# A change to a kernel

A Trainium2 kernel in raw Bass. Each change is traced through the code before it is run; then its result is given, and at the end why.

## The inputs

From the reference program:

~~~python
D_MODEL = 1024
BATCH = 1
SEQ = 256
DEPTH = 1
CHUNK = 64
N_META = 16
Q_BLOCK = 128
EPS = 1e-6
GLA_HEADS = 4
GLA_DK = 64
GLA_DV = 128
GLA_GATE_RANK = 16
GLA_TAU = 16.0
GLA_QK = GLA_HEADS * GLA_DK
GLA_VW = GLA_HEADS * GLA_DV
MLA_HEADS = 4
MLA_Q_RANK = 256
MLA_KV_RANK = 128
MLA_NOPE = 128
MLA_ROPE = 64
MLA_V = 128
MLA_OUT = MLA_HEADS * MLA_V
ROPE_BASE = 10000.0
D_MIX = GLA_VW + MLA_OUT
IN_WIDTHS = (GLA_QK, GLA_QK, GLA_VW, GLA_VW, GLA_GATE_RANK, MLA_Q_RANK, MLA_KV_RANK, MLA_ROPE)
D_IN = sum(IN_WIDTHS)
N_GROUPS = 8
EXPERTS_PER_GROUP = 8
N_EXPERTS = N_GROUPS * EXPERTS_PER_GROUP
TOP_K = 2
D_EXPERT = 512
MOE_BLOCK = 128
DEPTH_2 = 2
N_MEM = 256
N_MIXERS = 2
D_MIX_2 = D_MODEL
XA_HEADS = 4
XA_HEAD_DIM = D_MODEL // 16
D_XA = XA_HEADS * XA_HEAD_DIM
D_TOK = D_MIX_2 - D_XA
CONV_WIDTH = 3
ML_HEADS = 4
ML_HEAD_DIM = D_TOK // ML_HEADS
ML_CHUNK = 64
QK_CONV_WIDTH = 4
D_FF = 256 * int(math.ceil(8 * D_MODEL / 3 / 256))
LN_EPS = 1e-5
def setup_inputs(seed=0):
    out = dict(first_inputs(seed))
    for name, value in second_inputs(seed + 1).items():
        if name != "x":
            out[name + "_2"] = value
    return out
def setup_inputs(seed=0):
    import zlib
    import numpy as np
    out = dict(_drawn_inputs(seed))
    spreads = {}
    factors = {'gla_out_norm': 17.936,
     'mla_q_norm': 5.203,
     'mla_kv_norm': 6.314,
     'router_group_b': 33.719,
     'router_expert_b': 21.985,
     'head_norm_g_2': 29.938,
     'gla_b_a': 3.688,
     'ffn_norm': 7.242}
    for name, (base, spread) in spreads.items():
        noise = np.random.default_rng([zlib.crc32(name.encode()), seed]).standard_normal(out[name].shape)
        drawn = base * np.exp(spread * noise) if base else spread * noise
        out[name] = __import__('jax').numpy.asarray(drawn.astype(out[name].dtype))
    for name, factor in factors.items():
        out[name] = (out[name] * factor).astype(out[name].dtype)
    return out
~~~

## The kernel

This version passes the check below. Parts that the changes do not touch are left out, as marked.

~~~python
import numpy as np
from contextlib import ExitStack
import concourse.bass as bass
from concourse import mybir
F32 = mybir.dt.float32
I32 = mybir.dt.int32
ALU = mybir.AluOpType
ACT = mybir.ActivationFunctionType
AX = mybir.AxisListType
P = 128
D = 1024
KD = D // P
S = 256
TT = S // P
META = 16
L = S + META
# ... lines 17 to 23 left out
MH, NOPE, ROPE, MV = 4, 128, 64, 128
# ... lines 25 to 31 left out
QUAD = P // SLOT
# ... lines 33 to 38 left out
SLOTS = 8
XCHUNKS = 3 * NE
XH, XD = 4, 64
NM = 256
# ... lines 43 to 45 left out
FC = 256
NFC = FF // FC
ALPHA = 4.0 ** 0.25
CW, QW = 3, 4
class Chain:
    def __init__(self, sem):
        self.sem, self.n = sem, 0
# ... lines 53 to 56 left out
    def mark(self, ins):
        self.n += 1
        ins.then_inc(self.sem, 1)
        return self.n
# ... lines 61 to 94 left out
class Front:
    def __init__(self, K, M, E, Y):
        self.K, self.M, self.E, self.Y, self.nc, self.ps, self.dram = K, M, E, Y, K.nc, K.ps, K.dram
        sem = K.sem
# ... lines 99 to 105 left out
    def sync(self, sp):
        K, M, Y, ld, dram = self.K, self.M, self.Y, self.ld, self.dram
# ... lines 108 to 124 left out
        for half in range(2):
            lo = half * ROPE
# ... lines 127 to 162 left out
    def tensor(self, pe):
        K, M, Y, ps, ld = self.K, self.M, self.Y, self.ps, self.ld
        uS = M.uT
        us = M.uT[:, :, META:L]
        def group(o, lhs, rhs):
            for k in range(KD):
                i = pe.matmul(o, lhs(k), rhs(k), start=(k == 0), stop=(k == KD - 1))
            return i
# ... lines 171 to 274 left out
        for n, (b, lo) in enumerate(((3, 0), (3, S), (0, 0), (0, S))):
# ... lines 276 to 285 left out
        def scores(qt, bank, n):
            for hh in range(MH):
                b, lo = bank(hh)
# ... lines 289 to 397 left out
        Y, ps = self.Y, self.ps
# ... lines 399 to 413 left out
        K, M, ps = self.K, self.M, self.ps
# ... lines 415 to 417 left out
        K, M, Y, ps, ld, dram = self.K, self.M, self.Y, self.ps, self.ld, self.dram
# ... lines 419 to 438 left out
        for dst, src in small:
# ... lines 440 to 540 left out
        K, ps = self.K, self.ps
# ... lines 542 to 549 left out
    def vector(self, v):
        K, M, ps, ld = self.K, self.M, self.ps, self.ld
# ... lines 552 to 635 left out
        def highest(n, src):
            v.wait_ge(self.mla, MLA["s0"] + n)
            c(v.tensor_reduce(M.mx[:, 2 * n:2 * n + 2], src, AX.X, ALU.max))
            v.tensor_scalar(M.mx[:, 2 * n:2 * n + 2], M.mx[:, 2 * n:2 * n + 2], -SCALE, None, ALU.mult).then_inc(self.v_mla, 1)
# ... lines 640 to 737 left out
        K, M = self.K, self.M
        at = [M.gtm[:, 0:2 * TT * NE // (RANKS - 1) + 1, :].rearrange("p e r -> p (e r)")[:, n * TT * NE:(n + 1) * TT * NE]
              .rearrange("p (t e) -> p t e", t=TT) for n in range(2)]
        for n, mark in enumerate((M.x1, M.x2)):
# ... lines 742 to 747 left out
        K, M, ps = self.K, self.M, self.ps
# ... lines 749 to 765 left out
        K, M, ps = self.K, self.M, self.ps
# ... lines 767 to 769 left out
        K, M = self.K, self.M
# ... lines 771 to 787 left out
        K.pc(g, g.affine_select(out=K.earlier[:, :], in_=K.ones[:, :], compare_op=ALU.is_gt, fill=0.0, base=0, pattern=[[1, P]],
                                channel_multiplier=-1))
# ... lines 790 to 823 left out
class Experts:
    def __init__(self, K, E, N, X, front):
        sem = K.sem
        self.front = front
        self.K, self.E, self.N, self.X, self.nc, self.ps = K, E, N, X, K.nc, K.ps
        self.spent = sem("e_spent")
# ... lines 830 to 846 left out
    def sync(self, sp):
        K, E = self.K, self.E
        src = [K.dram["expert_w_" + kind][0].rearrange("e (p k) n -> e p (k n)", p=P) for kind in ("gate", "up", "down")]
        for c in range(SLOTS, XCHUNKS):
            if c == 3 * QUAD * OVER_AT:
                used = self.over(sp)
# ... lines 853 to 864 left out
            dst = E.W[:, c % SLOTS, :]
# ... lines 866 to 879 left out
            else:
                sp.wait_ge(self.spent, c - SLOTS + 1)
                dst = dst.rearrange("p (e k n) -> p e k n", e=QUAD, k=2)
                for k in range(2):
                    sp.dma_start(dst[:, :, k, :], expert_chunk(K, c)[:, :, k, :]).then_inc(self.half[c % QUAD] if k else E.arrived[c % SLOTS], 16)
    def tensor(self, pe):
        K, E, N, ps = self.K, self.E, self.N, self.ps
        def gather(sem=None):
# ... lines 888 to 917 left out
        def out_of_slice(c, m, f2):
# ... lines 919 to 927 left out
            i.then_inc(self.spent, 1)
# ... lines 929 to 953 left out
        def wait_chunk(c):
            pe.wait_ge(E.arrived[c % SLOTS], 16 * (c // SLOTS + 1 + 2 * (c >= SLOTS)))
# ... lines 956 to 959 left out
        for q in range(QUADS):
# ... lines 961 to 964 left out
            into(0, at % SLOTS, q % 2, 2 * q + 1, first=(q == 0), within=(lambda: mixing(0)) if q == 0 else None).then_inc(self.spent, QUAD)
# ... lines 966 to 977 left out
            into(1, (at + QUAD) % SLOTS, q % 2, first=(q == 0)).then_inc(self.spent, QUAD)
# ... lines 979 to 981 left out
            if q < QUADS - 1:
                wait_four(at + 2 * QUAD)
                out_of((at + 2 * QUAD) % SLOTS).then_inc(self.spent, QUAD)
# ... lines 985 to 1002 left out
            if q == OVER_AT - 1:
                x = q % 2
                used = self.over(pe)
# ... lines 1006 to 1023 left out
    def scalar(self, a):
        K, E, N, ps, dram = self.K, self.E, self.N, self.ps, self.K.dram
# ... lines 1026 to 1031 left out
        for q in range(QUADS):
            at = 3 * QUAD * q
            a.wait_ge(self.spent, at + QUAD)
# ... lines 1035 to 1046 left out
            if q == 4:
                a.wait_ge(self.ln_mm, 1)
                a.activation(N.lnT[:, :], ps[:, 7, 0:170], ACT.Copy).then_inc(self.ln_out, 1)
            a.wait_ge(self.h_mm, q + 1)
            a.activation(E.hT[:, :, :], ps[:, 0, :].rearrange("p (f n) -> p f n", f=4), ACT.Copy).then_inc(self.h_out, 1)
# ... lines 1052 to 1055 left out
            a.wait_ge(self.spent, at + 3 * QUAD)
            a.activation(E.y[:, :], ps[:, 2:4, :].rearrange("p b n -> p (b n)"), ACT.Copy).then_inc(self.y_out, 1)
            if q == OVER_AT - 1:
                x = q % 2
                used = self.over(a)
                with a.Fori(0, OVER_QUADS) as o:
                    with a.If(used > o * QUAD):
# ... lines 1063 to 1067 left out
                        a.activation(E.hT[:, :, :], ps[:, 0, :].rearrange("p (f n) -> p f n", f=4), ACT.Copy).then_inc(self.o_h_out, 1)
                        a.wait_ge(self.o_done, o + 1)
                        a.wait_ge(self.o_mix_out, o + 1)
                        a.activation(E.y[:, :], ps[:, 2:4, :].rearrange("p b n -> p (b n)"), ACT.Copy).then_inc(self.o_y, 1)
    def last_tail(self, a):
        K, E, N, ps = self.K, self.E, self.N, self.ps
        for m in range(2):
            cols = slice(m * 512, (m + 1) * 512)
            a.wait_ge(self.spent, XCHUNKS - 2 + 2 * m)
            a.activation(E.y[:, cols], ps[:, 2 + m, :], ACT.Copy).then_inc(self.y_out, 1)
# ... lines 1078 to 1085 left out
    def vector(self, v):
        K, E, N, ps = self.K, self.E, self.N, self.ps
# ... lines 1088 to 1101 left out
        def choose(q):
# ... lines 1103 to 1118 left out
            v.tensor_tensor(E.mix[:, :, :], E.one[:, 0, :, :], E.one[:, 1, :, :], ALU.add).then_inc(self.mixed, 1)
# ... lines 1120 to 1127 left out
        for q in range(QUADS):
# ... lines 1129 to 1134 left out
            v.wait_ge(self.spent, at + 2 * QUAD)
# ... lines 1136 to 1148 left out
            if q == OVER_AT - 1:
                x = q % 2
                used = self.over(v)
# ... lines 1152 to 1170 left out
RING = 8
FPOS = 3 * NFC
AT_CONV = FPOS
AT_FFN = [0, FPOS + 14, 2 * FPOS + 14, 3 * FPOS + 31]
AT_LSTM = 3 * FPOS + 14
CHUNKS = 4 * FPOS + 31
SUMS = 5
TAIL = 3
# ... lines 1179 to 1184 stand in the diff
def sum_before(n, x):
    order = [(m, y) for m in range(4) for y in range(FPOS)]
    for m, y in reversed(order[:order.index((n, x))]):
        if sum_slot(m, y) == sum_slot(n, x):
            return m, y
def whole(K, M, E, N, X, Y, out):
    nc, ps, sem, dram, h = K.nc, K.ps, K.sem, K.dram, K.h
    names = ("spent", "used", "sum", "post", "hsum", "tx", "lone", "kept", "act", "hid", "bank", "mv", "root", "zn", "turned", "xt_v", "xt_a", "rows", "stored",
             "ld_lstm")
# ... lines 1194 to 1200 stand in the diff
    moe = Experts(K, E, N, X, front)
    W = X.ring
    wg = [dram["ffn_w_gate_2"][n // 2, n % 2].rearrange("(k p) n -> p k n", p=P) for n in range(4)]
# ... lines 1204 to 1210 left out
    OUT_K = [3, 0, 1, 2]
    E, QE = CW - 1, QW - 1
    SC = XD ** -0.5
    w8 = lambda i: W[:, i % RING, :].rearrange("p (k c) -> p k c", k=KD)
# ... lines 1215 to 1217 left out
    rowg = lambda j: dram["final_norm"] if j == 0 else dram["ln_g_2"][(j - 1) // 3, (j - 1) % 3]
    rowb = lambda j: dram["ln_b_2"][(j - 1) // 3, (j - 1) % 3]
    gT = lambda j, k: N.lnT[:, 8 * j + k:8 * j + k + 1]
# ... lines 1221 to 1226 stand in the diff
        @block.sync
        def _(sp):
            def load(i, dst, src):
                if i >= RING:
                    sp.wait_ge(s["spent"], i - RING + 1)
                elif i == 0:
                    sp.wait_ge(moe.spent, XCHUNKS - QUAD)
                sp.dma_start(dst, src).then_inc(arrived[i % RING], 16)
# ... lines 1235 to 1258 left out
            for t in range(TT):
                for m in range(2):
                    sp.wait_ge(s["rows"], 6 * TT + 2 * t + m + 1)
# ... lines 1262 to 1264 left out
        def _(pe):
# ... lines 1266 to 1281 left out
            def ffn(n, j):
                at, t0, t1 = AT_FFN[n], slice(0, P), slice(P, S)
                def product(c, p):
                    bank, lo = GU[p]
                    bank += 4 if c % 2 == 0 else 0
                    for which in range(2):
                        i = at + 2 * c + which
                        w, m = w8(i), N.sums[:, sum_slot(n, 2 * c + which), :, :].rearrange("p j (k f) -> p j k f", k=4)
                        for k in range(4):
                            a, b = {1: (w[:, k, 0:P], N.xT[:, k, t0]), 2: (w[:, 4 + k, 0:P], N.xT[:, 4 + k, t0]),
                                    3: (m[:, 3, k, :], N.xT[:, 4 + k, t1]), 4: (w[:, 4 + k, P:FC], N.xs[:, 3, k, :]),
                                    5: (m[:, 0, k, :], N.xs[:, 0, k, :]), 6: (m[:, 1, k, :], N.xs[:, 1, k, :]),
                                    7: (m[:, 2, k, :], N.xs[:, 2, k, :])}[p]
                            mm = pe.matmul(ps[:, bank, lo + which * P:lo + (which + 1) * P], a, b, start=(k == 0), stop=(k == 3))
                        if p == 1 and which:
                            mm.then_inc(s["lone"], 1)
                        if p == 6:
                            mm.then_inc(s["used"], 1)
                        if p == 4:
                            mm.then_inc(s["spent"], 1)
                def plain(c):
# ... lines 1303 to 1316 stand in the diff
                    w, m = w2(i), N.sums[:, sum_slot(n, 2 * NFC + c), :, :]
                    a, b = {1: (N.hT[:, c, 0, :], w[:, 0, 0:512]), 2: (N.hT[:, c, 2, :], w[:, 1, 0:512]),
                            3: (N.hs[:, q, 3, :], w[:, 1, 512:D]), 4: (N.hT[:, c, 3, :], m[:, 3, :]),
                            5: (N.hs[:, q, 0, :], m[:, 0, :]), 6: (N.hs[:, q, 1, :], m[:, 1, :]), 7: (N.hs[:, q, 2, :], m[:, 2, :])}[p]
                    mm = pe.matmul(ps[:, DB[p], :], a, b, start=(c == 0), stop=(c == NFC - 1))
                    if p == 4:
                        mm.then_inc(s["spent"], 1)
                    elif c == NFC - 1:
                        mm.then_inc(s["bank"], 1)
                def wait_down(c):
                    wait_chunk(pe, at + 2 * NFC + c)
                    pe.wait_ge(s["sum"], FPOS * n + 2 * NFC + c + 1)
# ... lines 1329 to 1338 left out
                mixed(0)
                mixed(1)
# ... lines 1341 to 1352 stand in the diff
                for c in range(2, NFC - TAIL):
                    wait_down(c)
# ... lines 1355 to 1365 left out
            def group(i, bank):
                wait_chunk(pe, i)
                for f2 in range(2):
                    for k in range(KD):
                        mm = pe.matmul(ps[:, bank, f2 * S:(f2 + 1) * S], w8(i)[:, k, f2 * P:(f2 + 1) * P], N.xT[:, k, :],
                                       start=(k == 0), stop=(k == KD - 1))
                mm.then_inc(s["spent"], 1)
            def tile_group(i, bank, t):
                if t == 0:
                    wait_chunk(pe, i)
                for f2 in range(2):
                    for k in range(KD):
                        mm = pe.matmul(ps[:, bank, f2 * S + t * P:f2 * S + (t + 1) * P], w8(i)[:, k, f2 * P:(f2 + 1) * P],
                                       N.xT[:, k, t * P:(t + 1) * P], start=(k == 0), stop=(k == KD - 1))
                return mm
            def scores(layer):
                pe.wait_ge(xs["qx"], layer + 1)
                for t in range(TT):
                    for pair in range(2):
                        for par in range(2):
                            rows = slice(64 * par, 64 * (par + 1))
                            mm = pe.matmul(ps[:, 4 + 2 * t + par, pair * NM:(pair + 1) * NM], X.qx[rows, pair, t * P:(t + 1) * P],
                                           K.memk[rows, layer, pair, :], start=True, stop=True)
                mm.then_inc(xs["xs_mm"], 1)
            def turn_p(layer):
                pe.wait_ge(xs["share"], layer + 1)
# ... lines 1392 to 1395 left out
                i.then_inc(xs["xt_mm"], 1)
            def attend(layer):
                pe.wait_ge(xs["xt_out"], layer + 1)
                for m2 in range(2):
                    for m in range(2):
                        for par in range(2):
                            hh, turned = 2 * m2 + par, 2 * par + m2
                            mm = pe.matmul(ps[XD * par:XD * (par + 1), 4, m2 * S:(m2 + 1) * S], K.memv[:, layer, m, hh * XD:(hh + 1) * XD],
                                           X.xpT[:, turned::XH, m, :], start=(m == 0), stop=(m == 1))
                mm.then_inc(xs["xy_mm"], 1)
            def out_part(at, n, t, m):
                for k2 in range(2):
                    mm = pe.matmul(yb(t, m), X.mixT[:, 2 * OUT_K[n] + k2, t * P:(t + 1) * P], w2(at + n)[:, k2, m * 512:(m + 1) * 512],
                                   start=(n == 0 and k2 == 0), stop=(n == 3 and k2 == 1))
                if t == 1 and m == 1:
                    mm.then_inc(s["spent"], 1)
                elif n == 3:
                    mm.then_inc(s["bank"], 1)
            def out_memory(at, layer):
                wait_chunk(pe, at)
                pe.wait_ge(xs["xy_out"], layer + 1)
# ... lines 1417 to 1430 left out
            def conv():
                at = AT_CONV
                first_tile(1)
                tile_group(at, 0, 0)
                turn(1, 1)
                tile_group(at + 1, 1, 0)
# ... lines 1437 to 1458 stand in the diff
                out_memory(at + 10, 0)
                out_rest(at + 10, tail, 2)
            def lstm():
                at = AT_LSTM
                def gates(t):
                    for k in range(KD):
                        for f2 in range(2):
                            pe.matmul(ps[32 * f2:32 * f2 + HH, 0, t * P:(t + 1) * P], X.wgate[:, k, f2 * HH:(f2 + 1) * HH],
                                      N.xT[:, k, t * P:(t + 1) * P], start=(k == 0), stop=(k == KD - 1))
# ... lines 1468 to 1475 left out
                tile_group(at, 1, 1).then_inc(s["spent"], 1)
                tile_group(at + 1, 2, 1).then_inc(s["spent"], 1)
# ... lines 1478 to 1483 left out
                pe.wait_ge(ls["pad"], 1)
                group(at + 5, 2)
                pe.wait_ge(ls["pad"], 2)
# ... lines 1487 to 1489 left out
                for hh in range(HH):
                    mm = pe.matmul(ps[:, 6 + hh // 2, (hh % 2) * S:(hh % 2 + 1) * S], X.rowsel[:, hh, :], X.Mr[:, :],
                                   start=True, stop=True)
                mm.then_inc(ls["bc_mm"], 1)
# ... lines 1494 to 1498 left out
                def token_group(i, bank):
                    wait_chunk(pe, i)
                    for t in range(TT):
                        for k in range(KD):
                            mm = pe.matmul(ps[:, bank, t * FC:(t + 1) * FC], N.xT[:, k, t * P:(t + 1) * P], w8(i)[:, k, :],
                                           start=(k == 0), stop=(k == KD - 1))
                    mm.then_inc(s["spent"], 1)
                pe.wait_ge(ls["pad"], 3)
                token_group(at + 7, 0)
                pe.wait_ge(ls["col"], 1)
                pe.wait_ge(ls["pad"], 4)
                token_group(at + 8, 1)
                pe.wait_ge(ls["pad"], 5)
                token_group(at + 9, 2)
                PART = [(0, 1, 0), (2, 1, 64), (3, 4, 0), (5, 4, 64)]
                pe.wait_ge(ls["silu"], 6)
                pe.wait_ge(xs["xy_out"], 2)
# ... lines 1516 to 1519 left out
                for st in range(TT):
                    for hh in range(HH):
                        A = PART[hh][0]
                        pe.matmul(shared(hh, st), X.cv[:, 6 + A, st * P:(st + 1) * P], X.cv[:, A, st * P:S], start=(hh < 2), stop=False)
                for st in range(TT):
                    for hh in range(HH):
                        B, lo = PART[hh][1:]
                        mm = pe.matmul(shared(hh, st), X.cv[lo:lo + 64, 6 + B, st * P:(st + 1) * P], X.cv[lo:lo + 64, B, st * P:S],
                                       start=False, stop=(hh >= 2))
                mm.then_inc(ls["sc_mm"], 1)
                pe.wait_ge(ls["pad"], 6)
                token_group(at + 10, 3)
                pe.wait_ge(ls["pt"], 4)
                for t in range(TT):
                    for hh in range(HH):
                        o = ps[:, 4 + 2 * t + hh // 2, (hh % 2) * 256:(hh % 2) * 256 + HD + 1]
                        for st in range(t + 1):
                            mm = pe.matmul(o, X.wt[:, st, hh, t * P:(t + 1) * P], X.va[:, st, hh, :], start=(st == 0), stop=(st == t))
                mm.then_inc(ls["num_mm"], 1)
# ... lines 1539 to 1565 left out
        def _(a):
            def load_rows(j):
                a.wait_ge(s["rows"], TT * j)
# ... lines 1569 to 1578 left out
            def spread(j, t):
                a.wait_ge(s["turned"], 4 * j + 2 * t + 2)
                for k in range(4):
                    src = ps[:, turned_at(j, t) + 1, k * P:(k + 1) * P]
                    dst = N.xT[:, 4 + k, t * P:(t + 1) * P]
                    if j:
                        i = a.activation(dst, src, ACT.Identity, scale=gT(j, 4 + k), bias=bT(j, 4 + k))
                    else:
                        i = a.activation(dst, src, ACT.Copy, scale=gT(j, 4 + k))
# ... lines 1588 to 1590 left out
            def ffn(n, j, first=False):
                at = AT_FFN[n]
                if first:
                    for f2 in range(2):
                        a.dma_start(X.bg[32 * f2:32 * f2 + HH, :], dram["b_gates_2"][0, f2 * HH:(f2 + 1) * HH].unsqueeze(1)).then_inc(s["ld_lstm"], 16)
                    a.dma_start(X.hg[:, :], dram["head_norm_g_2"][0].rearrange("h d -> (h d)").partition_broadcast(P)).then_inc(s["ld_lstm"], 16)
# ... lines 1597 to 1608 stand in the diff
                    if c < NFC - 2:
                        keep(c + 2)
                    if c == 2:
                        load_rows(j + 1)
                a.wait_ge(s["bank"], BANK_AT[j + 1] + 1)
                a.activation(N.pd[:, :], ps[:, DB[1], :], ACT.Copy).then_inc(s["kept"], 1)
                warm_root()
                norm(j + 1)
            def exps(layer):
                a.wait_ge(xs["xmax"], layer + 1)
                for n in range(TT * XH):
                    a.activation(X.xp[:, n, :], ps[:, 4 + n // 2, (n % 2) * NM:(n % 2 + 1) * NM], ACT.Exp, bias=X.xmx[:, n:n + 1],
                                 scale=SC, accum_out=X.xsum[:, n:n + 1]).then_inc(xs["xp"], 1)
            def p_out(layer):
                a.wait_ge(xs["xt_mm"], layer + 1)
# ... lines 1624 to 1639 stand in the diff
                load_rows(5)
                a.wait_ge(ls["na"], 1)
                K.ac(a, a.activation(X.fe[:, :], X.fe[:, :], ACT.Exp))
# ... lines 1643 to 1645 left out
                exps(1)
                p_out(1)
                for g in range(6):
                    a.wait_ge(ls["conv"], g + 1)
                    a.activation(X.cv[:, 2 * g:2 * g + 2, :], X.cv[:, 2 * g:2 * g + 2, :], ACT.Silu).then_inc(ls["silu"], 1)
# ... lines 1651 to 1656 left out
                for n in range(3):
                    a.wait_ge(s["spent"], AT_LSTM + 11 + n)
# ... lines 1659 to 1674 left out
        def _(v):
            c = lambda i: K.vc(v, i)
            def summed(j, t, m, scale, last):
                if 2 * t + m < 3:
                    v.wait_ge(s["bank"], BANK_AT[j] + 2 * t + m + 1)
                else:
                    v.wait_ge(s["spent"], last)
# ... lines 1682 to 1686 left out
            def scaled(j, t):
                v.wait_ge(s["root"], TT * (j - 1) + t + 1)
                c(v.reciprocal(N.root[:, t:t + 1], N.root[:, t:t + 1]))
                for m in range(2):
                    hm = h[:, t, m * 512:(m + 1) * 512]
                    v.tensor_scalar(hm, hm, N.mv[:, t, 0:1], N.root[:, t:t + 1], ALU.subtract, ALU.mult).then_inc(s["zn"], 1)
            def spread(j, t):
                v.wait_ge(s["turned"], 4 * j + 2 * t + 1)
                for k in range(4):
                    src = ps[:, turned_at(j, t), k * P:(k + 1) * P]
                    dst = N.xT[:, k, t * P:(t + 1) * P]
# ... lines 1698 to 1702 left out
            def rows(j):
                v.wait_ge(moe.ld_rows, 16 if j == 0 else 16 + 32 * j)
                for t in range(TT):
                    v.wait_ge(s["turned"], 4 * j + 2 * t + 2)
                    if j:
                        c(v.tensor_tensor(h[:, t, :], h[:, t, :], N.g[:, :], ALU.mult))
                        v.tensor_tensor(h[:, t, :], h[:, t, :], N.b[:, :], ALU.add).then_inc(s["rows"], 1)
                    else:
                        v.tensor_tensor(h[:, t, :], h[:, t, :], N.g[:, :], ALU.mult).then_inc(s["rows"], 1)
# ... lines 1712 to 1720 left out
            def merged(n, j, scale, last):
                add = lambda t, m, x: K.vc.mark(v.scalar_tensor_tensor(out=h[:, t, m * 512:(m + 1) * 512], in0=x, scalar=scale,
                                                                       in1=h[:, t, m * 512:(m + 1) * 512], op0=ALU.mult, op1=ALU.add))
                after = lambda n: v.wait_ge(K.vc.sem, n)
                got = lambda n: v.wait_ge(s["bank"], BANK_AT[j] + n)
# ... lines 1726 to 1732 stand in the diff
                c(add_last(0, 0, prod(2), scale))
                stats(0, 0)
                got(3)
                u2 = both(0, N.pd[:, :], prod(6))
                got(4)
                after(u2)
                u4 = both(1, N.ud[:, 0, :], prod(5))
                y = add(1, 0, N.ud[:, 0, :])
                after(u4)
# ... lines 1742 to 1758 left out
                v.wait_ge(s["spent"], last)
# ... lines 1760 to 1770 left out
            def last_rows(t):
# ... lines 1772 to 1775 left out
                centred = [K.vc.mark(v.scalar_tensor_tensor(out=h[:, t, m], in0=h[:, t, m], scalar=N.mv[:, t, 0:1], in1=N.g[:, m],
                                                            op0=ALU.subtract, op1=ALU.mult)) for m in cols]
                for m, n in zip(cols, centred):
                    v.wait_ge(K.vc.sem, n)
                    v.scalar_tensor_tensor(out=h[:, t, m], in0=h[:, t, m], scalar=N.root[:, t:t + 1], in1=N.b[:, m],
                                           op0=ALU.mult, op1=ALU.add).then_inc(s["rows"], 1)
            def add_last(t, m, x, scale):
                hm = h[:, t, m * 512:(m + 1) * 512]
                return v.scalar_tensor_tensor(out=hm, in0=x, scalar=scale, in1=hm, op0=ALU.mult, op1=ALU.add)
            def weight_sums(n, x):
                i, before = AT_FFN[n] + x, sum_before(n, x)
# ... lines 1787 to 1793 stand in the diff
                o = N.sums[:, sum_slot(n, x), :, :]
                if x < 2 * NFC:
                    o, w = o.rearrange("p j (k f) -> p j k f", k=4), w8(i)
                    a11, a12, a21, a22 = w[:, 0:4, 0:P], w[:, 4:8, 0:P], w[:, 0:4, P:FC], w[:, 4:8, P:FC]
                    first = K.vc.mark(v.tensor_tensor(o[:, 0], a21, a22, ALU.add))
                    v.tensor_tensor(o[:, 2], a11, a21, ALU.subtract)
                    v.wait_ge(K.vc.sem, first)
                    c(v.tensor_tensor(o[:, 1], o[:, 0], a11, ALU.subtract))
                    v.tensor_tensor(o[:, 3], a12, o[:, 1], ALU.subtract).then_inc(s["sum"], 1)
                else:
                    w = w2(i)
                    b11, b12, b21, b22 = w[:, 0, 0:512], w[:, 0, 512:D], w[:, 1, 0:512], w[:, 1, 512:D]
                    first = K.vc.mark(v.tensor_tensor(o[:, 0], b12, b11, ALU.subtract))
                    v.tensor_tensor(o[:, 2], b22, b12, ALU.subtract)
# ... lines 1808 to 1814 stand in the diff
                first = K.vc.mark(v.tensor_tensor(N.xs[:, 0], b12, b11, ALU.subtract))
                v.tensor_tensor(N.xs[:, 2], b22, b12, ALU.subtract)
                v.wait_ge(K.vc.sem, first)
                c(v.tensor_tensor(N.xs[:, 1], b22, N.xs[:, 0], ALU.subtract))
                v.tensor_tensor(N.xs[:, 3], b21, N.xs[:, 1], ALU.subtract).then_inc(s["tx"], 1)
            def ffn(n, j):
                at = AT_FFN[n]
# ... lines 1822 to 1828 stand in the diff
                    base = 4 if cc % 2 == 0 else 0
# ... lines 1830 to 1836 stand in the diff
                    v.wait_ge(K.vc.sem, u2)
                    u3 = K.vc.mark(v.tensor_tensor(u(1), u(0), prod(7), ALU.add))
                    u4 = K.vc.mark(v.tensor_tensor(u(2), u(0), prod(5), ALU.add))
                    v.wait_ge(K.vc.sem, u3)
                    v.tensor_tensor(o(1, 1), u(1), prod(5), ALU.add)
                    v.wait_ge(K.vc.sem, u4)
                    v.tensor_tensor(o(0, 1), u(2), prod(3), ALU.add)
                    v.tensor_tensor(o(1, 0), u(1), prod(4), ALU.add).then_inc(s["post"], 1)
                def hidden(cc):
                    v.wait_ge(s["act"], NFC * n + cc + 1)
                    v.tensor_tensor(N.hT[:, cc, :, :], N.act[:, cc % 2, :, :], N.cb[:, cc % 2, :, 1, :], ALU.mult).then_inc(s["hid"], 1)
                def hidden_sums(cc):
                    v.wait_ge(s["hid"], NFC * n + cc + 1)
                    if cc >= 4:
                        v.wait_ge(s["spent"], at + 2 * NFC + cc - 3)
                    o, x = N.hs[:, cc % 4], N.hT[:, cc]
                    first = K.vc.mark(v.tensor_tensor(o[:, 0], x[:, 1], x[:, 3], ALU.add))
                    v.tensor_tensor(o[:, 2], x[:, 0], x[:, 1], ALU.subtract)
# ... lines 1855 to 1861 stand in the diff
                    post(cc)
                    weight_sums(n, 2 * cc + 4)
                    weight_sums(n, 2 * cc + 5)
                    hidden(cc)
                    if cc == 0:
                        rows(j)
                    if cc >= NFC - 2:
                        for m in range(2):
                            hidden_sums(2 * (cc - NFC + 2) + m)
                for cc in range(4, NFC):
                    weight_sums(n, 2 * NFC + cc)
# ... lines 1873 to 1877 left out
            def queries(layer, bank, at):
                v.wait_ge(s["spent"], at + 1)
                v.tensor_copy(X.qx[:, :, :], ps[:, bank, :].rearrange("p (j t) -> p j t", j=2)).then_inc(xs["qx"], 1)
            def highest(layer):
                v.wait_ge(xs["xs_mm"], layer + 1)
                c(v.tensor_reduce(X.xmx[:, :], ps[:, 4:8, :].rearrange("p b (n m) -> p (b n) m", n=2), AX.X, ALU.max))
                v.tensor_scalar(X.xmx[:, :], X.xmx[:, :], -SC, None, ALU.mult).then_inc(xs["xmax"], 1)
            def shares(layer):
                v.wait_ge(xs["xp"], TT * XH * (layer + 1))
                c(v.reciprocal(X.xsum[:, :], X.xsum[:, :]))
                v.tensor_tensor(X.xp[:, :, :], X.xp[:, :, :], mid(X.xsum[:, :], NM), ALU.mult).then_inc(xs["share"], 1)
            def turned_out(layer):
                v.wait_ge(xs["xy_mm"], layer + 1)
# ... lines 1891 to 1923 stand in the diff
            def lstm():
                at = AT_LSTM
                rows(4)
                queries(1, 1, at)
# ... lines 1928 to 1931 left out
                c(v.memset(X.pad[:, :, 0:QE], 0.0))
# ... lines 1933 to 1936 left out
                def padded(g):
                    v.wait_ge(s["spent"], at + 2 + g)
                    v.tensor_copy(X.pad[:, 2 * g:2 * g + 2, QE:QE + S], ps[:, (2 + g) % 4, :].rearrange("p (j t) -> p j t", j=2))\
                     .then_inc(ls["pad"], 1)
                    v.wait_ge(ls["pad"], g + 1)
# ... lines 1942 to 1949 left out
                def values(n):
                    v.wait_ge(s["spent"], at + 8 + n)
                    for t in range(TT):
                        lo = n * FC
# ... lines 1954 to 2030 left out
            v.wait_ge(moe.spent, XCHUNKS)
# ... lines 2032 to 2038 left out
            lstm()
            ffn(3, 5)
# ... lines 2041 to 2046 stand in the diff
            g.affine_select(out=X.wt[:, 1, :, P:S], in_=X.wt[:, 1, :, P:S], compare_op=ALU.is_ge, fill=0.0, base=0,
                            pattern=[[0, HH], [1, P]], channel_multiplier=-1).then_inc(ls["masked"], 1)
# ... lines 2049 to 2052 left out
def place(nc, into, prefix, at, end, **shapes):
    for name, (shape, dt) in shapes.items():
        into.tiles[name] = nc.alloc_sbuf_tensor_at(prefix + name, list(shape), dt, offset=at)
        at += -(-int(np.prod(shape[1:])) * 4 // 32) * 32
        assert at <= end, (name, at - end)
    return at
def f(*shape):
    return (shape, F32)
def network(nc, dram, out):
    K = Kit()
    K.nc, K.dram = nc, dram
    with ExitStack() as ctx:
        K.sem = lambda name: ctx.enter_context(nc.semaphore(name))
        K.vc, K.ac, K.pc = Chain(K.sem("v_chain")), Chain(K.sem("a_chain")), Chain(K.sem("p_chain"))
        K.ps = ctx.enter_context(nc.psum_tensor("banks", [P, 8, 512], F32))
        base = -(-nc.sbuf_base // 32) * 32
        size = (nc.sbuf_usable_end - base) // 128 * 128
        ctx.enter_context(nc.sbuf_tensor("arena", [P, size // 4], F32))
        end = base + size
# ... lines 2072 to 2074 left out
        at = place(nc, K, "c_", c1, end, memv=f(P, 2, TT, XH * XD))
        N, E, M, X, Y = Kit(), Kit(), Kit(), Kit(), Kit()
        at = place(nc, N, "n_", at, end, lnT=f(P, 170), stats=f(P, TT, 2, 6), mv=f(P, TT, 2), root=f(P, TT), ss=f(P, 2, TT), warm=f(P, 1))
        at = place(nc, K, "k_", at, end, gate=f(P, 2, TT), slot=f(P, 2, TT), slotq=f(P, QUADS, 2 * TT),
                   table=((1, OVER_QUADS * QUAD + 1), I32))
        work = place(nc, E, "e_", at, end, fng=f(P, KD))
        A = end - SLOTS * 16384
        T = [A + n * 16384 for n in range(SLOTS)]
# ... lines 2083 to 2085 left out
        E.arrived = [K.sem(f"e_arrived{n}") for n in range(SLOTS)]
# ... lines 2087 to 2130 left out
        place(nc, M, "r_", n0 + 2048, n0 + 4096, cnt=f(P, NE), nb=f(P, NE), ends=f(P, NE), first=f(P, 2, TT))
# ... lines 2132 to 2135 left out
        place(nc, N, "n_", A - 4096, A, g=f(P, D))
        n1 = place(nc, X, "x_", low, A, b=f(P, D))
        place(nc, X, "x_", work, low, xT=f(P, KD, S))
        xe = place(nc, X, "x_", n1, A - 4096, mixT=f(P, KD, S), qx=f(P, 2, S), space=f(P, 2, S), hole=f(P, TT * XH, P),
              og=f(P, TT, TOK), room=f(P, 6, P), xmx=f(P, TT * XH), xsum=f(P, TT * XH), wgate=f(P, KD, 2 * HH), bg=f(32 + HH, 1), hg=f(P, TOK))
        place(nc, X, "x_", xe, A - 4096, fx=f(HH, S), fe=f(HH, S),
# ... lines 2142 to 2147 stand in the diff
              rowsel=f(HH, HH, P), wt=f(P, TT, HH, S), va=f(P, TT, HH, HD + 1))
        N.xT, N.b, N.act, N.hT, N.cb, N.us, N.xs, N.ud, N.sums, N.hs, N.p1, N.pd = X.xT, X.b, X.act, X.hT, X.cb, X.us, X.xs, X.ud, X.sums, X.hs, X.p1, X.pd
        X.hh = X.pad[:, :, :].rearrange("p i t -> p (i t)")[:, 0:TT * TOK].rearrange("p (t n) -> p t n", t=TT)
        X.cg = X.wt[:, :, :, :].rearrange("p a b t -> p (a b) t")[:, 0:6, :]
        N.junk = E.one[:, :, :, :].rearrange("p n t k -> p (n t k)")
# ... lines 2153 to 2176 left out
~~~

## The check

Each version is built for the chip and then run in the instruction-level simulator with its race detector on. The run must end, and the outputs must be finite and agree with the reference within bounds. A version can fail by a data race, a semaphore race, a deadlock, NaN or inf, wrong values, a read of memory that it has not written, or a refusal by the build. The simulator fills memory that was never written with NaN and refuses most reads of bytes that still belong to an earlier tile.

## Change 1, to the kernel above

~~~diff
--- before.py
+++ after.py
@@ -1179,6 +1179,8 @@
 SUM_AT = [0, 35, 68, 105]
 BANK_AT = [0, 0, 6, 9, 15, 21, 24]
 GU = {1: (0, 0), 2: (1, 0), 4: (1, 256), 6: (2, 0), 7: (2, 256), 5: (3, 0), 3: (3, 256)}
+CU = {2: (0, 0), 1: (0, P), 4: (0, 2 * P), 3: (1, 0), 5: (1, P), 7: (1, 2 * P), 6: (1, 3 * P)}
+PLAIN, SPLIT = 2, 8
 DB = {1: 0, 2: 1, 6: 2, 5: 3, 3: 4, 7: 5, 4: 6}
 def sum_slot(n, x):
     return (SUM_AT[n] + x) % SUMS
@@ -1194,7 +1196,7 @@
     s = {n: sem("s_" + n) for n in names}
     arrived = [sem(f"s_arrived{n}") for n in range(RING)]
     xs = {n: sem("x_" + n) for n in ("qx", "xs_mm", "xmax", "xp", "xt_mm", "xt_out", "share", "xy_mm", "xy_out")}
-    cs = {n: sem("c_" + n) for n in ("gate", "pad", "b")}
+    cs = {n: sem("c_" + n) for n in ("gate", "b", "sum")}
     ls = {n: sem("l_" + n) for n in ("gates", "na", "lf", "em_in", "em", "row", "pad", "conv", "silu", "va", "og", "bc_mm", "col_mm",
                                      "col", "wt", "masked", "sc_mm", "pt", "num_mm", "hv", "hroot", "ogg", "y", "y_mm", "y_out")}
     front = Front(K, M, E, Y)
@@ -1221,6 +1223,10 @@
     bT = lambda j, k: N.lnT[:, 56 + 8 * (j - 1) + k:56 + 8 * (j - 1) + k + 1]
     cw = lambda m, j: N.lnT[:, 104 + 6 * j + m:104 + 6 * j + m + 1]
     qw = lambda m, j: N.lnT[:, 122 + 12 * j + m:122 + 12 * j + m + 1]
+    def extra(n):
+        return SPLIT if n else 0
+    def csum(n):
+        return (X.csum1 if n % 2 else X.csum0)[:, :, :].rearrange("p j (k f) -> p j k f", k=4)
     def wait_chunk(pe, i):
         pe.wait_ge(arrived[i % RING], 16 * (i // RING + 1))
     with nc.Block() as block:
@@ -1303,14 +1309,14 @@
                     wait_chunk(pe, at + 2 * c)
                     wait_chunk(pe, at + 2 * c + 1)
                     if c >= 2:
-                        pe.wait_ge(s["post"], NFC * n + c - 1)
+                        pe.wait_ge(s["post"], extra(n) + NFC * n + c - 1)
                     product(c, 1)
                     product(c, 2)
                 def mixed(c):
                     pe.wait_ge(s["sum"], FPOS * n + 2 * c + 2)
                     for p in (3, 5, 7, 6, 4):
                         if c == 0 and p == 5:
-                            pe.wait_ge(s["tx"], n + 1)
+                            pe.wait_ge(s["tx"], n + 1 + (n > 0))
                         product(c, p)
                 def down(c, p):
                     i, q = at + 2 * NFC + c, c % 4
@@ -1341,12 +1347,12 @@
                 for c in range(2, NFC):
                     plain(c)
                     mixed(c)
-                pe.wait_ge(s["post"], NFC * n + NFC - 1)
+                pe.wait_ge(s["post"], extra(n) + NFC * n + NFC - 1)
                 for c in range(2):
                     wait_down(c)
                     for p in (1, 2, 6, 5):
                         down(c, p)
-                pe.wait_ge(s["post"], NFC * n + NFC)
+                pe.wait_ge(s["post"], extra(n) + NFC * n + NFC)
                 for c in range(2):
                     for p in (3, 7, 4):
                         down(c, p)
@@ -1437,22 +1443,45 @@
                 both_tiles(1)
                 tile_group(at, 0, 1).then_inc(s["spent"], 1)
                 tile_group(at + 1, 1, 1).then_inc(s["spent"], 1)
-                group(at + 2, 2)
+                def split(n):
+                    i, base, m = at + PLAIN + n, 2 if n % 2 == 0 else 0, csum(n)
+                    w = w8(i)
+                    def product(p):
+                        b, lo = CU[p]
+                        for k in range(4):
+                            l, r = {1: (w[:, k, 0:P], N.xT[:, k, 0:P]), 2: (w[:, 4 + k, 0:P], N.xT[:, 4 + k, 0:P]),
+                                    3: (m[:, 3, k, :], N.xT[:, 4 + k, P:S]), 4: (w[:, 4 + k, P:FC], N.xs[:, 3, k, :]),
+                                    5: (m[:, 0, k, :], N.xs[:, 0, k, :]), 6: (m[:, 1, k, :], N.xs[:, 1, k, :]),
+                                    7: (m[:, 2, k, :], N.xs[:, 2, k, :])}[p]
+                            mm = pe.matmul(ps[:, base + b, lo:lo + P], l, r, start=(k == 0), stop=(k == 3))
+                        return mm
+                    wait_chunk(pe, i)
+                    if n == 1:
+                        pe.wait_ge(cs["gate"], 1)
+                    if n >= 2:
+                        pe.wait_ge(s["post"], NFC + n - 1)
+                    product(2)
+                    product(1).then_inc(s["lone"], 1)
+                    pe.wait_ge(cs["sum"], n + 1)
+                    product(3)
+                    if n == 0:
+                        pe.wait_ge(s["tx"], 2)
+                    product(5)
+                    product(7)
+                    product(6).then_inc(s["used"], 1)
+                    pe.wait_ge(s["kept"], NFC + 1 + n + 1)
+                    product(4).then_inc(s["spent"], 1)
+                split(0)
                 scores(0)
-                group(at + 3, 3)
-                group(at + 4, 0)
+                split(1)
+                split(2)
                 turn_p(0)
-                pe.wait_ge(cs["gate"], 1)
-                group(at + 5, 1)
-                pe.wait_ge(cs["pad"], 1)
-                group(at + 6, 2)
+                split(3)
+                split(4)
                 attend(0)
-                pe.wait_ge(cs["gate"], 2)
-                group(at + 7, 3)
-                pe.wait_ge(cs["pad"], 2)
-                group(at + 8, 0)
-                pe.wait_ge(cs["gate"], 3)
-                group(at + 9, 1)
+                split(5)
+                split(6)
+                split(7)
                 def tail(n, t):
                     if t == 0:
                         pe.wait_ge(cs["b"], n)
@@ -1597,12 +1626,12 @@
                     a.dma_start(X.wgate[:, :, :], wl[:, :, 4 * TOK:4 * TOK + 2 * HH]).then_inc(ls["gates"], 16)
                 def keep(c):
                     base = 4 if c % 2 == 0 else 0
-                    a.wait_ge(s["lone"], NFC * n + c + 1)
+                    a.wait_ge(s["lone"], extra(n) + NFC * n + c + 1)
                     a.activation(N.p1[:, c % 2, :, :], ps[:, base, 0:FC].rearrange("p (w t) -> p w t", w=2), ACT.Copy).then_inc(s["kept"], 1)
                 keep(0)
                 keep(1)
                 for c in range(NFC):
-                    a.wait_ge(s["post"], NFC * n + c + 1)
+                    a.wait_ge(s["post"], extra(n) + NFC * n + c + 1)
                     if c >= 2:
                         a.wait_ge(s["hid"], NFC * n + c - 1)
                     a.activation(N.act[:, c % 2, :, :], N.cb[:, c % 2, :, 0, :], ACT.Silu).then_inc(s["act"], 1)
@@ -1624,16 +1653,21 @@
                 a.activation(X.xpT[:, :, :, :].rearrange("p n m t -> p (n m t)"), ps[:, 4:8, :].rearrange("p b n -> p (b n)"),
                              ACT.Copy).then_inc(xs["xt_out"], 1)
             def conv():
-                def gate(g):
-                    a.wait_ge(s["spent"], AT_CONV + 2 * g + 2)
-                    a.activation(X.cg[:, 2 * g:2 * g + 2, :], ps[:, (1 + 2 * g) % 4, :].rearrange("p (j t) -> p j t", j=2),
-                                 ACT.Copy).then_inc(cs["gate"], 1)
+                def keep(n):
+                    a.wait_ge(s["lone"], NFC + n + 1)
+                    if n >= 2:
+                        a.wait_ge(s["post"], NFC + n - 1)
+                    a.activation(N.p1[:, n % 2, 0, :], ps[:, 2 if n % 2 == 0 else 0, P:2 * P], ACT.Copy).then_inc(s["kept"], 1)
+                a.wait_ge(s["spent"], AT_CONV + 2)
+                a.activation(X.cg[:, 0:2, :], ps[:, 1, :].rearrange("p (j t) -> p j t", j=2), ACT.Copy).then_inc(cs["gate"], 1)
+                keep(0)
+                exps(0)
+                keep(1)
+                keep(2)
+                p_out(0)
+                for n in range(3, 8):
+                    keep(n)
                 load_rows(2)
-                gate(0)
-                exps(0)
-                gate(1)
-                p_out(0)
-                gate(2)
                 warm_root()
                 norm(2)
             def lstm():
@@ -1726,7 +1760,7 @@
                 prod = lambda p: ps[:, DB[p], :]
                 stats = lambda t, m: v.bn_stats(N.stats[:, t, m, :], h[:, t, m * 512:(m + 1) * 512])
                 both = lambda o, x, y: K.vc.mark(v.tensor_tensor(N.ud[:, o, :], x, y, ALU.add))
-                v.wait_ge(s["kept"], (NFC + 1) * (n + 1))
+                v.wait_ge(s["kept"], extra(n) + (NFC + 1) * (n + 1))
                 x = add(0, 0, N.pd[:, :])
                 got(2)
                 after(x)
@@ -1787,7 +1821,7 @@
                 if before:
                     m, y = before
                     if y < 2 * NFC:
-                        v.wait_ge(s["used"], 2 * NFC * m + y + 1)
+                        v.wait_ge(s["used"], extra(m) + 2 * NFC * m + y + 1)
                     else:
                         v.wait_ge(s["spent"], AT_FFN[m] + y + 1)
                 wait_chunk(v, i)
@@ -1808,7 +1842,7 @@
                     v.wait_ge(K.vc.sem, first)
                     c(v.tensor_tensor(o[:, 1], b22, o[:, 0], ALU.subtract))
                     v.tensor_tensor(o[:, 3], b21, o[:, 1], ALU.subtract).then_inc(s["sum"], 1)
-            def token_sums(n, j):
+            def token_sums(j):
                 v.wait_ge(s["xt_v"], TT * (j + 1))
                 v.wait_ge(s["xt_a"], TT * (j + 1))
                 b11, b12, b21, b22 = N.xT[:, 0:4, 0:P], N.xT[:, 0:4, P:S], N.xT[:, 4:8, 0:P], N.xT[:, 4:8, P:S]
@@ -1822,7 +1856,7 @@
                 def post(cc):
                     v.wait_ge(s["spent"], at + 2 * cc + 2)
                     if n or cc:
-                        v.wait_ge(s["post"], NFC * n + cc)
+                        v.wait_ge(s["post"], extra(n) + NFC * n + cc)
                     if cc >= 2:
                         v.wait_ge(s["act"], NFC * n + cc - 1)
                         v.wait_ge(s["hid"], NFC * n + cc - 1)
@@ -1830,7 +1864,7 @@
                     prod = lambda p: ps[:, base + GU[p][0], GU[p][1]:GU[p][1] + 256].rearrange("p (w t) -> p w t", w=2)
                     u = lambda i: N.us[:, i, :, :]
                     o = lambda f2, t: N.cb[:, cc % 2, 2 * f2 + t, :, :]
-                    v.wait_ge(s["kept"], (NFC + 1) * n + cc + 1)
+                    v.wait_ge(s["kept"], extra(n) + (NFC + 1) * n + cc + 1)
                     one = N.p1[:, cc % 2, :, :]
                     u2 = K.vc.mark(v.tensor_tensor(u(0), one, prod(6), ALU.add))
                     v.tensor_tensor(o(0, 0), one, prod(2), ALU.add)
@@ -1855,7 +1889,7 @@
                     v.wait_ge(K.vc.sem, first)
                     c(v.tensor_tensor(o[:, 1], o[:, 0], x[:, 0], ALU.subtract))
                     v.tensor_tensor(o[:, 3], x[:, 2], o[:, 1], ALU.subtract).then_inc(s["hsum"], 1)
-                token_sums(n, j)
+                token_sums(j)
                 weight_sums(n, 2)
                 weight_sums(n, 3)
                 for cc in range(NFC):
@@ -1891,33 +1925,62 @@
                 v.tensor_copy(X.mixT[:, 6:8, :], ps[:, 4, :].rearrange("p (m t) -> p m t", m=2)).then_inc(xs["xy_out"], 1)
             def conv():
                 at = AT_CONV
-                rows(1)
-                c(v.memset(X.pad[:, :, 0:QE], 0.0))
-                queries(0, 0, at)
+                def post(n, dst):
+                    v.wait_ge(s["spent"], at + PLAIN + n + 1)
+                    v.wait_ge(s["kept"], NFC + 1 + n + 1)
+                    if n:
+                        v.wait_ge(s["post"], NFC + n)
+                    base = 2 if n % 2 == 0 else 0
+                    prod = lambda p: ps[:, base + CU[p][0], CU[p][1]:CU[p][1] + P]
+                    u = lambda i: N.us[:, i, 0, :]
+                    o = lambda f2, t: dst[:, f2, t * P:(t + 1) * P]
+                    one = N.p1[:, n % 2, 0, :]
+                    u2 = K.vc.mark(v.tensor_tensor(u(0), one, prod(6), ALU.add))
+                    v.tensor_tensor(o(0, 0), one, prod(2), ALU.add)
+                    v.wait_ge(K.vc.sem, u2)
+                    u3 = K.vc.mark(v.tensor_tensor(u(1), u(0), prod(7), ALU.add))
+                    u4 = K.vc.mark(v.tensor_tensor(u(2), u(0), prod(5), ALU.add))
+                    v.wait_ge(K.vc.sem, u3)
+                    v.tensor_tensor(o(1, 1), u(1), prod(5), ALU.add)
+                    v.wait_ge(K.vc.sem, u4)
+                    v.tensor_tensor(o(0, 1), u(2), prod(3), ALU.add)
+                    v.tensor_tensor(o(1, 0), u(1), prod(4), ALU.add).then_inc(s["post"], 1)
                 def product(g):
-                    v.wait_ge(cs["gate"], g + 1)
-                    v.wait_ge(s["spent"], at + 2 * g + 3)
-                    v.tensor_tensor(X.pad[:, 2 * g:2 * g + 2, E:E + S], X.cg[:, 2 * g:2 * g + 2, :],
-                                    ps[:, (2 + 2 * g) % 4, :].rearrange("p (j t) -> p j t", j=2), ALU.mult).then_inc(cs["pad"], 1)
-                    v.wait_ge(cs["pad"], g + 1)
+                    x = X.pad[:, 2 * g:2 * g + 2, E:E + S]
+                    if g == 0:
+                        v.wait_ge(cs["gate"], 1)
+                    v.wait_ge(s["post"], NFC + 2 * g + 1)
+                    c(v.tensor_tensor(x, X.cg[:, 2 * g:2 * g + 2, :], x, ALU.mult))
                     for m in (2 * g, 2 * g + 1):
                         c(v.tensor_scalar(X.cv[:, m, :], X.pad[:, m, E:E + S], cw(m, E), None, ALU.mult))
                         for q in range(E):
                             c(v.scalar_tensor_tensor(out=X.cv[:, m, :], in0=X.pad[:, m, q:q + S], scalar=cw(m, q),
                                                      in1=X.cv[:, m, :], op0=ALU.mult, op1=ALU.add))
                 def gated(g):
-                    v.wait_ge(s["spent"], at + 8 + g)
-                    v.tensor_tensor(X.mixT[:, 2 * g:2 * g + 2, :], X.cv[:, 2 * g:2 * g + 2, :],
-                                    ps[:, (3 + g) % 4, :].rearrange("p (j t) -> p j t", j=2), ALU.mult).then_inc(cs["b"], 1)
+                    x = X.mixT[:, 2 * g:2 * g + 2, :]
+                    v.wait_ge(s["post"], NFC + 6 + g)
+                    v.tensor_tensor(x, X.cv[:, 2 * g:2 * g + 2, :], x, ALU.mult).then_inc(cs["b"], 1)
+                x_at = lambda g: X.pad[:, 2 * g:2 * g + 2, E:E + S]
+                c_at = lambda g: X.cg[:, 2 * g:2 * g + 2, :]
+                b_at = lambda g: X.mixT[:, 2 * g:2 * g + 2, :]
+                c(v.memset(X.pad[:, :, 0:QE], 0.0))
+                queries(0, 0, at)
+                token_sums(1)
+                highest(0)
+                post(0, x_at(0))
                 product(0)
-                highest(0)
                 shares(0)
+                post(1, c_at(1))
+                post(2, x_at(1))
                 product(1)
+                post(3, c_at(2))
+                post(4, x_at(2))
                 product(2)
-                gated(0)
                 turned_out(0)
-                gated(1)
-                gated(2)
+                for g in range(3):
+                    post(5 + g, b_at(g))
+                    gated(g)
+                rows(1)
                 weight_sums(1, 0)
                 weight_sums(1, 1)
                 norm(2, 1.0 / ALPHA, at + 14)
@@ -2041,6 +2104,18 @@
         @block.gpsimd
         def _(g):
             front.gpsimd(g)
+            for n in range(8):
+                g.wait_ge(s["spent"], AT_CONV)
+                if n >= 2:
+                    g.wait_ge(s["used"], 2 * NFC + n - 1)
+                wait_chunk(g, AT_CONV + PLAIN + n)
+                o, w = csum(n), w8(AT_CONV + PLAIN + n)
+                a11, a12, a21, a22 = w[:, 0:4, 0:P], w[:, 4:8, 0:P], w[:, 0:4, P:FC], w[:, 4:8, P:FC]
+                first = K.pc.mark(g.tensor_tensor(o[:, 0], a21, a22, ALU.add))
+                g.tensor_tensor(o[:, 2], a11, a21, ALU.subtract)
+                g.wait_ge(K.pc.sem, first)
+                K.pc(g, g.tensor_tensor(o[:, 1], o[:, 0], a11, ALU.subtract))
+                g.tensor_tensor(o[:, 3], a12, o[:, 1], ALU.subtract).then_inc(cs["sum"], 1)
             g.wait_ge(ls["wt"], TT * HH)
             g.affine_select(out=X.wt[:, 0, :, 0:P], in_=X.wt[:, 0, :, 0:P], compare_op=ALU.is_ge, fill=0.0, base=0,
                             pattern=[[0, HH], [1, P]], channel_multiplier=-1).then_inc(ls["masked"], 1)
@@ -2142,6 +2217,8 @@
               ar=f(HH, S), Mr=f(HH, S), em=f(HH, S), col=f(P, 16), den=f(P, TT * HH, 1), hst=f(P, 8, 6), hmv=f(P, 8, 2), hrs=f(P, 8))
         place(nc, X, "x_", n1, A - 4096, act=f(P, 2, 4, P), cb=f(P, 2, 4, 2, P), us=f(P, 3, 2, P), xs=f(P, 4, 4, P), p1=f(P, 2, 2, P))
         place(nc, X, "x_", xe, A - 4096, hs=f(P, 4, 4, P))
+        place(nc, X, "x_", xe, A - 4096, csum0=f(P, 4, 512))
+        place(nc, X, "x_", T[4] + 51360, end, csum1=f(P, 4, 512))
         place(nc, X, "x_", n1 + 4096, A - 4096, ud=f(P, 3, 512), pd=f(P, 512))
         place(nc, X, "x_", T[4], end, sums=f(P, SUMS, 4, 512), hT=f(P, NFC, 4, P))
         place(nc, X, "x_", T[4], end, xp=f(P, TT * XH, NM), xpT=f(P, TT * XH, 2, P), pad=f(P, 12, S + QW - 1), cv=f(P, 12, S),
~~~

### Trace

1. Inventory, in diff order.
- Constants: `CU`, `PLAIN, SPLIT = 2, 8`. Semaphore `cs["pad"]` goes and `cs["sum"]` comes. `extra(n)` and `csum(n)` are new.
- PE ffn: `post` and `tx` thresholds shift.
- PE conv: eight `group` calls become `split(0..7)` on banks 0-3.
- ScalarE: `lone` and `post` thresholds shift. In conv the gates are replaced by one gate and `keep(0..7)`; `load_rows(2)` moves later.
- VectorE: `kept`, `used` and `post` thresholds shift; `token_sums(j)` loses an argument. Conv gets `post(n, dst)`, in-place `product` and `gated`, and `rows(1)` at the end.
- GpSimd: eight weight-sum sets into `csum0`/`csum1`.
- Placement: `csum0` at `xe`, `csum1` at `T[4] + 51360`.

2. Constants. FF = 256·11, so NFC = 11, FPOS = 33, AT_CONV = 33 and AT_FFN[1] = 47. Conv uses chunks 33 to 46. The split chunks are 35 to 42, and the output chunks start at `at + 10` = 43, as before. `spent` still rises once per chunk: 34 and 35 from the tile groups, 36+n from `split(n)`.

3. Does every shifted count agree? ffn(0) leaves `lone` 11, `used` 22 (two per c), `post` 11, `kept` 12 (eleven keeps plus `pd`) and `tx` 1. Each split adds one to `lone` and `used`; each conv keep adds one to `kept` and each conv post one to `post`, so all four gain 8, which is `extra(n)` for n ≥ 1. `tx` gains one: ffn(1) waits 1+1+1 = 3 and ffn(3) waits 5, both exact. `act` and `hid` gain nothing and keep their formulas. `weight_sums` uses `extra(m)` of the earlier network, the right index. Any further use in left-out lines is not visible.

4. Conv thresholds by trips.
- n=0: keep waits `lone` 12; PE waits `kept` 13, `cs["sum"]` 1 and `tx` 2; post waits `spent` 36 and `kept` 13.
- n=4: PE waits `post` 14, the value after post(2). GpSimd waits `used` 25, the value after split(2). keep waits `post` 14.
- n=7: PE waits `post` 17 (post(5)), `kept` 20 and `cs["sum"]` 8; `spent` becomes 43 and post(7) waits 43.
All are met by exactly the intended increment.

5. Can the four streams block each other? PE split(0) needs csum 0, keep(0) and `tx` 2. VectorE runs `token_sums(1)` before `highest(0)`, so `tx` arrives before VectorE waits on scores. PE then does scores, VectorE highest, ScalarE exps. post(0) and product(0) need only split(0); shares(0) needs exps. split(1) needs `kept` 14 from keep(1), placed after exps(0). split(2) needs `post` 12, as does keep(2). turn_p needs `share`, issued after product(0), and p_out follows it. split(3) needs `post` 13 from post(1), after shares. keep(3) follows p_out, whose `xt_mm` comes from turn_p, earlier on PE. split(4), then attend; VectorE reaches `turned_out(0)` after post(4), with attend not dependent on anything later. split(7) waits on post(5), after `turned_out`, whose `xy_mm` comes from attend before split(5). `load_rows(2)` waits `rows` 4, made after gated(2), and ScalarE has nothing pending before it but the finished keeps. The chain drains.

6. PSUM banks. Even n uses 2 and 3, odd n uses 0 and 1. `keep` reads columns P:2P of the base bank while PE writes 3, 5, 7 and 6 in base+1. Product 4, back in the base bank, waits on `kept`. VectorE's post waits on both `spent` and `kept`, so it meets neither PE nor ScalarE there. split(n+2) waits for post(n). First use of bank 1 waits `cs["gate"]`. Bank 0's reader is `queries`, and scores(0), before split(1), waits `qx`. Could split(0) reach bank 3 while a transpose reader still holds it? The tile groups consume the whole xT, which the readers of transposed banks produce, though the waits in `both_tiles` are left out. The banks of `yb` are left out as well. The old tail readers held 3, 0 and 1 and the new ones hold 0 to 3, so only bank 2 is a new question, and it cannot be settled from print.

7. Does clearing of written-bits damage an earlier product? By the Trainium skill's page on PSUM, a first matmul clears bits, not data. Products 2, 1 and 4 share a bank but each group finishes its four k steps before the next opens. No partial sum is lost.

8. SBUF overlays from n1: mixT 0-8192, qx to 10240, space to 12288, hole to 16384, og to 22528, room to 25600. The ffn tiles: us 12288-15360, xs 15360-23552, p1 23552-25600. So conv's us, xs and p1 touch hole, og and room, not qx, mixT, xmx or xsum. TOK is 768 here and og has no printed use in conv.

9. `csum1` from T[4]: xp and xpT end at 16384, pad 12432 padded to 12448 ends 28832, cv ends 41120, rowsel 43168, wt 51360, and va follows. `csum1` is 51360-59552 of 65536. It starts just beyond wt, which holds cg, so cg is safe. It overlaps hT (40960-63488) of ffn(0) and the later va. `csum0` lies on hs, of the same 8192 bytes. GpSimd waits `spent` 33, the last ffn(0) down product. PE completes matmuls in program order, and `merged` treats that count as the last result, so PE's reads of hT and hs are finished. A missing fit cannot arise for `csum0`, since hs has its size and start.

10. GpSimd operands: all SBUF, [P,4,128] fp32 on both sides. The Trainium skill's GPSIMD page warns that consecutive Pool instructions are no barrier between cores. Here o1 waits for o0 through `K.pc.sem`, and o3 is behind `K.pc(g, ...)`; the operations also stay on their own partitions. o2 precedes o1 on every core, so `cs["sum"]` covers it. Ring reuse: the load waits `spent` for the chunk, raised after `cs["sum"]` was awaited. csum reuse waits `used` of n-2, and product 6 is the last reader of m.

11. VectorE arithmetic. Products match the ffn's seven, and `post` forms the same four outputs with [f2, t] layout. Each add has one PSUM input, within the one-PSUM-input limit. Destinations: at+2 to x(0), at+3 to cg(1), at+4 to x(1), at+5 to cg(2), at+6 to x(2), at+7..9 to b, the old assignment. product(g) waits `post` 12, 14 and 16; gated(g) waits 17, 18 and 19. The memset of pad columns 0:3 includes data column 2, but it is chained before post(0) writes. In-place multiply uses identical element positions.

12. `rows(1)` last: it touches h, g and b. Besides `rows(1)` itself, only PE's `turn(1, 1)` reads h in conv before norm(2), and `rows(1)` waits for it through `turned`; g/b are reloaded only after `rows` 4. `weight_sums(1, 0)` and `(1, 1)` write slots 0 and 1 over xp and xpT, after `turned_out` has seen attend finish.

13. Weighing. No fault follows from the printed lines. The riskiest new access is GpSimd's write of `csum1` over hT, closed by `g.wait_ge(s["spent"], AT_CONV)`. Residual doubt lies in unseen bank choices, unseen counts, and the slightly larger rounding of the seven-product form. The forecast is a pass.

Verdict before the run: it passes the check (chance of passing: 84 in 100).

### Result

The version passed the check. It also gave the right result on a Trainium2 chip.

## Why change 1 passed

A near version failed with a data race:

~~~text
PsumBankConflict: PSUM bank conflict (core 0): Activation READ(banks) and the earlier PE WRITE(banks) both use PSUM bank 2, partitions 0-31, and nothing orders them: the earlier instruction is PE instruction #3208 and engine Activation is only synchronized with PE instructions through #3198.
Prior Instruction I-4676 :  PE Matmult out=[dt.float32@banks_set+1408:[[4096, 128], [1, 128]]] in=[dt.float32@x_xs_232_set+128:[[2048, 128], [1, 128]], dt.float32@x_csum0_235_set+128:[[2048, 128], [1, 128]]] start_tensor_calc=False stop_tensor_calc=False tile_size=(128, 128) tile_position=(0, 0) 
[cut]
~~~

From that version to this one:

~~~diff
--- before.py
+++ after.py
@@ -1180,5 +1180,5 @@
 BANK_AT = [0, 0, 6, 9, 15, 21, 24]
 GU = {1: (0, 0), 2: (1, 0), 4: (1, 256), 6: (2, 0), 7: (2, 256), 5: (3, 0), 3: (3, 256)}
-CU = {1: (0, 0), 2: (0, P), 6: (0, 2 * P), 5: (0, 3 * P), 7: (1, 0), 3: (1, P), 4: (1, 2 * P)}
+CU = {2: (0, 0), 1: (0, P), 4: (0, 2 * P), 3: (1, 0), 5: (1, P), 7: (1, 2 * P), 6: (1, 3 * P)}
 PLAIN, SPLIT = 2, 8
 DB = {1: 0, 2: 1, 6: 2, 5: 3, 3: 4, 7: 5, 4: 6}
@@ -1461,6 +1461,6 @@
                     if n >= 2:
                         pe.wait_ge(s["post"], NFC + n - 1)
+                    product(2)
                     product(1).then_inc(s["lone"], 1)
-                    product(2)
                     pe.wait_ge(cs["sum"], n + 1)
                     product(3)
@@ -1470,4 +1470,5 @@
                     product(7)
                     product(6).then_inc(s["used"], 1)
+                    pe.wait_ge(s["kept"], NFC + 1 + n + 1)
                     product(4).then_inc(s["spent"], 1)
                 split(0)
@@ -1657,5 +1658,5 @@
                     if n >= 2:
                         a.wait_ge(s["post"], NFC + n - 1)
-                    a.activation(N.p1[:, n % 2, 0, :], ps[:, 2 if n % 2 == 0 else 0, 0:P], ACT.Copy).then_inc(s["kept"], 1)
+                    a.activation(N.p1[:, n % 2, 0, :], ps[:, 2 if n % 2 == 0 else 0, P:2 * P], ACT.Copy).then_inc(s["kept"], 1)
                 a.wait_ge(s["spent"], AT_CONV + 2)
                 a.activation(X.cg[:, 0:2, :], ps[:, 1, :].rearrange("p (j t) -> p j t", j=2), ACT.Copy).then_inc(cs["gate"], 1)
~~~

It could most easily have broken where ScalarE's `keep(n)` copies product 1 out of PSUM while PE continues with the same split. Now `product(2)` and `product(1)` fill the base bank before `lone` is raised. Products 3, 5, 7 and 6 then go to `base + 1`, and `pe.wait_ge(s["kept"], NFC + 1 + n + 1)` holds `product(4)`, the only one that returns to the base bank, until the copy is done.

The near version had `5: (0, 3 * P)` and no such wait. Its message names a write at `banks_set+1408`, that is 2·512 + 384: bank 2, column 3·P. With operands `x_xs_232_set+128` and `x_csum0_235_set+128`, this is product 5 at k = 1 of an even split. ScalarE was ordered only through #3198, likely the last matmul of product 1, which raises `lone`; counting four matmuls per product, #3208 fits product 5 at k = 1. The columns are disjoint (0:P read, 3·P written), but the bank is shared.

The deciding rule is in the message and on the Trainium skill's PSUM page: accesses by two engines are kept apart by bank × quadrant, not by address. That page says the chip raises `PSUM_COLLISION`; the near version on a chip is not run.

The trace in hindsight. The forecast was right. Step 6 decided it: it places products 3, 5, 7 and 6 in base+1 and closes the return to the base bank with the wait on `kept`. Recounting gives `kept` 13 for n = 0 and 20 for n = 7, `used` 25 at n = 4, `tx` 3 and 5, and `csum1` at 51360 to 59552, all as written. Step 6 left the earlier use of banks 2 and 3 open, resting on the unprinted `both_tiles` and `yb` lines; step 9 leaned partly on unprinted lines of `merged`. The pass shows no conflict there under the checker, and the chip run gave the right result. Step 13's doubt about rounding is settled for the tested inputs. Its "riskiest new access" was the `csum1` overlay, whereas the near version failed at the `keep` read of step 6.

To carry over. When several matmul products are packed into one PSUM bank and another engine copies one of them out early, list every later PE write to that bank, disjoint columns included. Check that each one that shares a quadrant with the copy is ordered after it, as the wait on `kept` does here.
